# A change to a kernel

A Trainium2 kernel in Tile. Each change is traced through the code before it is run; then its result is given, and at the end why.

## The inputs

From the reference program:

~~~python
D_MODEL = 2048
BATCH = 1
SEQ = 256
DEPTH = 1
ATT_WIDTH = D_MODEL // 2
ATT_HEAD_DIM = 64
ATT_HEADS = ATT_WIDTH // ATT_HEAD_DIM
ATT_KV_HEADS = 4
ATT_KV_WIDTH = ATT_KV_HEADS * ATT_HEAD_DIM
WINDOW = 128
ATT_BLOCK = 128
ML_WIDTH = D_MODEL // 2
ML_HEADS = 4
ML_HEAD_DIM = ML_WIDTH // ML_HEADS
ML_CHUNK = 64
CONV_WIDTH = 4
F_BIAS_LO = 3.0
F_BIAS_HI = 6.0
N_BRANCHES = 2
PEER_HEADS = 8
N_KEYS = 128
N_EXPERTS = N_KEYS * N_KEYS
PEER_KEY_DIM = 128
PEER_TOPK_HALF = 16
PEER_TOPK = 16
PEER_TOKEN_BLOCK = 128
EPS = 1e-6
NEG_INF = -1e30
IN_SIZES = (ATT_WIDTH, ATT_KV_WIDTH, ATT_KV_WIDTH,
            ML_WIDTH, ML_WIDTH, ML_WIDTH, ML_WIDTH, ML_HEADS, ML_HEADS,
            N_BRANCHES * D_MODEL)
IN_WIDTH = sum(IN_SIZES)
F_OFFSET = ATT_WIDTH + 2 * ATT_KV_WIDTH + 4 * ML_WIDTH + ML_HEADS
kernel_name = "hybrid_swa_mlstm_peer_block"
_drawn_inputs = setup_inputs
def setup_inputs(seed: int = 0) -> dict:
    key = jax.random.key(seed)
    ks = jax.random.split(key, 20)
    f32 = jnp.float32
    def nrm(k, shape, scale):
        return jax.random.normal(k, shape, f32) * scale
    Dp = DEPTH
    b_in = nrm(ks[3], (Dp, IN_WIDTH), 0.02)
    b_in = b_in.at[:, F_OFFSET:F_OFFSET + ML_HEADS].add(jnp.linspace(F_BIAS_LO, F_BIAS_HI, ML_HEADS))
    return {
        "x": nrm(ks[0], (BATCH, SEQ, D_MODEL), 1.0),
        "norm_mix_g": 1.0 + nrm(ks[1], (Dp, D_MODEL), 0.02),
        "w_in": nrm(ks[2], (Dp, D_MODEL, IN_WIDTH), D_MODEL ** -0.5),
        "b_in": b_in,
        "conv_w": nrm(ks[4], (Dp, CONV_WIDTH, 2 * ML_WIDTH), CONV_WIDTH ** -0.5),
        "conv_b": nrm(ks[5], (Dp, 2 * ML_WIDTH), 0.02),
        "q_norm_g": 1.0 + nrm(ks[6], (Dp, ATT_HEAD_DIM), 0.02),
        "k_norm_g": 1.0 + nrm(ks[7], (Dp, ATT_HEAD_DIM), 0.02),
        "sinks": nrm(ks[8], (Dp, ATT_HEADS), 0.5),
        "ml_norm_g": 1.0 + nrm(ks[9], (Dp, ML_WIDTH), 0.02),
        "w_proj_att": nrm(ks[10], (Dp, ATT_WIDTH, D_MODEL), ATT_WIDTH ** -0.5),
        "w_proj_ml": nrm(ks[11], (Dp, ML_WIDTH, D_MODEL), ML_WIDTH ** -0.5),
        "w_out": nrm(ks[12], (Dp, D_MODEL, D_MODEL), D_MODEL ** -0.5),
        "norm_ffn_g": 1.0 + nrm(ks[13], (Dp, D_MODEL), 0.02),
        "w_peer_q": nrm(ks[14], (Dp, D_MODEL, PEER_HEADS * 2 * PEER_KEY_DIM), D_MODEL ** -0.5),
        "peer_keys": nrm(ks[15], (Dp, PEER_HEADS, 2, N_KEYS, PEER_KEY_DIM), PEER_KEY_DIM ** -0.5),
        "peer_u": nrm(ks[16], (Dp, N_EXPERTS, D_MODEL), D_MODEL ** -0.5),
        "peer_v": nrm(ks[17], (Dp, N_EXPERTS, D_MODEL), PEER_HEADS ** -0.5),
    }
def setup_inputs(seed=0):
    import zlib
    import numpy as np
    out = dict(_drawn_inputs(seed))
    spreads = {}
    factors = {'norm_mix_g': 2.693,
     'conv_b': 36.402,
     'q_norm_g': 6.733,
     'k_norm_g': 6.597,
     'sinks': 143.628,
     'ml_norm_g': 15.082,
     'norm_ffn_g': 13.741}
    for name, (base, spread) in spreads.items():
        noise = np.random.default_rng([zlib.crc32(name.encode()), seed]).standard_normal(out[name].shape)
        drawn = base * np.exp(spread * noise) if base else spread * noise
        out[name] = __import__('jax').numpy.asarray(drawn.astype(out[name].dtype))
    for name, factor in factors.items():
        out[name] = (out[name] * factor).astype(out[name].dtype)
    return out
~~~

## The kernel

This version passes the check below. Parts that the changes do not touch are left out, as marked.

~~~python
from contextlib import ExitStack
import concourse.bass as bass
import concourse.tile as tile
from concourse import mybir
from concourse._compat import with_exitstack
from concourse.masks import make_identity
F32 = mybir.dt.float32
F32R = mybir.dt.float32r
U32 = mybir.dt.uint32
I32 = mybir.dt.int32
AF = mybir.ActivationFunctionType
OP = mybir.AluOpType
AX = mybir.AxisListType
PSUM = bass.MemoryType.PSUM
DRAM = bass.MemoryType.DRAM
P = 128
T = 256
NT = T // P
D = 2048
KT = D // P
AH, AKV, DH = 16, 4, 64
MH, MD = 4, 256
PH, NK, TOPK = 8, 128, 16
NE = NK
EPS = 1e-6
NEG = -1e30
LOW = -3.0e38
HU = 1024
QU = 512
SP = 32
ND = T - SP
PARTS = P // SP
HD = D // PARTS
@with_exitstack
def hybrid_block_kernel(ctx: ExitStack, tc: tile.TileContext, a, out):
    nc = tc.nc
    V, S, G, PE = nc.vector, nc.scalar, nc.gpsimd, nc.tensor
    cst = ctx.enter_context(tc.tile_pool(name="cst", bufs=1))
    strm = ctx.enter_context(tc.tile_pool(name="strm", bufs=4))
    xx = ctx.enter_context(tc.tile_pool(name="xx", bufs=1))
    dram = ctx.enter_context(tc.tile_pool(name="dram", bufs=1, space=DRAM))
    pmm = ctx.enter_context(tc.tile_pool(name="pmm", bufs=4, space=PSUM))
    psd = ctx.enter_context(tc.tile_pool(name="psd", bufs=4, space=PSUM))
    def pool(stack, name, bufs=1):
        return stack.enter_context(tc.tile_pool(name=name, bufs=bufs, reuse_waits="tile"))
    S.preload_act_table_set("natural_log_exp_and_others")
    ident = cst.tile([P, P], F32, name="ident")
    make_identity(nc, ident)
    ones = cst.tile([P, P], F32, name="ones")
    V.memset(ones, 1.0)
    rb = cst.tile([P, T], F32, name="rb")
    rcol = cst.tile([P, NT], F32, name="rcol")
    gcol = cst.tile([P, 2 * KT], F32, name="gcol")
    nc.sync.dma_start(gcol, a["gcol"])
    def rows(src, n):
        return bass.AP(tensor=src.tensor, offset=src.offset, ap=[[0, P], [1, n]])
    def rsqrt_(dst, src, tmp, n):
        V.tensor_scalar(src, src, 1.0 / n, EPS, op0=OP.mult, op1=OP.add)
        S.activation(dst, src, AF.Ln)
        S.activation(dst, dst, AF.Exp, scale=-0.5)
        V.tensor_mul(tmp, dst, dst)
        V.tensor_mul(tmp, tmp, src)
        V.tensor_scalar(tmp, tmp, -0.5, 1.5, op0=OP.mult, op1=OP.add)
        V.tensor_mul(dst, dst, tmp)
    def sigm(dst, src, nbias=0.0):
        S.activation(dst, src, AF.Exp, scale=-1.0, bias=nbias)
        V.tensor_scalar(dst, dst, 1.0, 1e38, op0=OP.add, op1=OP.min)
        sh = list(dst.shape)
        r = wk.tile(sh, F32, name=f"sr{sh[1]}", bufs=2)
        S.activation(r, dst, AF.Ln)
        S.activation(r, r, AF.Exp, scale=-1.0)
        V.tensor_mul(dst, dst, r)
        V.scalar_tensor_tensor(dst, dst, 2.0, r, op0=OP.subtract, op1=OP.mult, reverse0=True)
    def split(hi, lo, src):
        S.activation(hi, src, AF.Copy)
        V.tensor_sub(lo, src, hi.bitcast(F32))
    def load(src):
        raw = strm.tile([P, HU], F32, name="raw")
        nc.sync.dma_start(raw, src)
        return raw
    def parts_of(raw):
        hi = strm.tile([P, HU], F32R, name="hi", bufs=2)
        lo = strm.tile([P, HU], F32R, name="lo", bufs=2)
        split(hi, lo, raw)
        return hi, lo
    side, later, rows_todo = [], [], []
    pace = [0.0, 0.0]
    row_rate = [0.0]
    def tick():
        f = side.pop(0)
        if callable(f):
            f()
        elif next(f, f) is None:
            side.insert(min(1, len(side)), f)
    def flush():
        while later:
            later.pop(0)()
    def drain():
        flush()
        while side:
            tick()
    def step(parts, consume, rate):
        now = later[:]
        later.clear()
        consume(parts)
        for f in now:
            f()
        pace[0] = min(pace[0] + rate, 4.0)
        while pace[0] >= 1.0 and side:
            pace[0] -= 1.0
            tick()
        if rows_todo:
            pace[1] += row_rate[0]
            if pace[1] >= 1.0:
                pace[1] -= 1.0
                rows_todo.pop(0)()
    def run(units, rate=1.0):
        ready = None
        for u in units:
            nxt = (parts_of(load(u[0])), u[1])
            if ready:
                step(*ready, rate)
            ready = nxt
        if ready:
            step(*ready, rate)
    def ws_units(src, X, evac, kts=KT):
        st = {}
        per = HU // P
        def consume(h):
            def f(parts):
                if h == 0:
                    st["ps"] = pmm.tile([P, QU], F32, name="mm")
                ps = st["ps"]
                hi, lo = parts
                for j in range(per):
                    k = h * per + j
                    w = slice(j * P, (j + 1) * P)
                    PE.matmul(ps, hi[:, w], X[:, k].rearrange("p s t -> p (s t)"), start=(k == 0), stop=False)
                for j in range(per):
                    k = h * per + j
                    w = slice(j * P, (j + 1) * P)
                    PE.matmul(ps[:, :T], lo[:, w], X[:, k, 0], start=False, stop=(k == kts - 1))
                if h == kts // per - 1:
                    evac(ps)
            return f
        return [(src[:, h * HU:(h + 1) * HU], consume(h)) for h in range(kts // per)]
    def wm_units(src, X, evac, pre):
# ... lines 148 to 150 left out
        def consume(h):
            def f(parts):
                if h == 0:
                    st["ps"] = [pmm.tile([P, QU], F32, name="mm") for _ in range(NT)]
                    pre()
                hi, lo = [[part[:, q * QU:(q + 1) * QU] for q in range(per)] for part in parts]
                todo = [(q, t) for q in range(per) for t in range(NT)]
                for q, t in todo:
                    k = h * per + q
                    ts = slice(t * P, (t + 1) * P)
                    PE.matmul(st["ps"][t], xh[:, k, ts], hi[q], start=(k == 0), stop=False)
                    PE.matmul(st["ps"][t], xl[:, k, ts], hi[q], start=False, stop=False)
                for q, t in todo:
                    k = h * per + q
                    ts = slice(t * P, (t + 1) * P)
                    PE.matmul(st["ps"][t], xh[:, k, ts], lo[q], start=False, stop=(k == KT - 1))
                if h == KT // per - 1:
                    for t in range(NT):
                        evac(t, st["ps"][t])
            return f
        return [(src[:, h * HU:(h + 1) * HU], consume(h)) for h in range(KT // per)]
    def total(dst, a_, b_):
        S.activation(dst, b_, AF.Copy)
        V.tensor_add(dst, a_, dst)
    def finish_norm(acc):
        ps = psd.tile([P, QU], F32, name="sd")
        PE.matmul(ps[:, :T], ones, acc, start=True, stop=True)
        nv = wk.tile([P, T], F32, name="nv", tag="b1", bufs=NB["b1"])
        nsc = wk.tile([P, T], F32, name="nsc", tag="b1", bufs=NB["b1"])
        S.activation(nv, ps[:, :T], AF.Copy)
        rsqrt_(rb, nv, nsc, D)
        pc = psd.tile([P, QU], F32, name="sd")
        for t in range(NT):
            PE.transpose(pc[:, t * P:(t + 1) * P], rb[:, t * P:(t + 1) * P], ident)
        V.tensor_copy(rcol, pc[:, 0:T:P])
    x1d = dram.tile([T, D], F32, name="x1d")
    xgd = dram.tile([P, KT, ND], F32, name="xgd")
    exd = dram.tile([SP, PH * TOPK], F32, name="exd")
    X = xx.tile([P, KT, 2, T], F32R, name="X")
    mixer = ExitStack()
    mg = pool(mixer, "mg", 1)
    acol = mg.tile([P, 2 * KT * 6 + 2 * KT], F32, name="acol")
# ... lines 193 to 198 left out
    at = mg.tile([P, KT // 2, 2, T], F32R, name="at")
    mlx = mg.tile([P, KT // 2, 2, T], F32R, name="mlx")
    sqa = mg.tile([P, T], F32, name="sqa")
    wk = pool(mixer, "wk", 2)
    NB = {"b4": 4, "b2": 3, "b1": 6}
    mixs = ExitStack()
    mix = pool(mixs, "mix", 1)
    nbg = mg.tile([P, 2 * KT], F32, name="nbg")
    def load_x(c):
        xt = wk.tile([P, 4, T], F32, name="xt", tag="b4", bufs=NB["b4"])
        nc.sync.dma_start(xt, a["xT"][:, c * 4:(c + 1) * 4])
        return xt
    def norm_x(c):
        xt = xts[c]
        for j in range(4):
            k = c * 4 + j
            sq = wk.tile([P, T], F32, name="sq", tag="b1", bufs=NB["b1"])
# ... lines 216 to 223 left out
            xg = wk.tile([P, T], F32, name="xg", tag="b1", bufs=NB["b1"])
            V.tensor_scalar(xg, xt[:, j], gcol[:, k:k + 1], None, op0=OP.mult)
            split(X[:, k, 0], X[:, k, 1], xg)
    bgt = mix.tile([2 * MH, 1], F32, name="bgt")
    diff = mix.tile([P, P], F32, name="diff")
    tri = mix.tile([P, P], F32, name="tri")
    mskT = mix.tile([P, P], F32, name="mskT")
    msk = mix.tile([P, 2, P], F32, name="msk")
    sel = mix.tile([MH, MH, P], F32, name="sel")
    snk = mix.tile([P, AH], F32, name="snk")
    def mixer_consts():
        nc.sync.dma_start(bgt, a["bgt"])
        G.iota(diff, pattern=[[1, P]], base=0, channel_multiplier=-1, allow_small_or_imprecise_dtypes=True)
        V.tensor_scalar(tri, diff, 0.0, None, op0=OP.is_ge)
        V.tensor_scalar(mskT, diff, 0.0, NEG, op0=OP.is_lt, op1=OP.mult)
        V.tensor_scalar(msk[:, 0], diff, 0.0, NEG, op0=OP.is_le, op1=OP.mult)
        V.tensor_scalar(msk[:, 1], diff, 0.0, NEG, op0=OP.is_gt, op1=OP.mult)
        V.tensor_copy(sel, ident[:MH, :MH].unsqueeze(2).to_broadcast([MH, MH, P]))
        nc.sync.dma_start(snk, rows(a["sinks"], AH))
    gt = mix.tile([P, NT, 2 * MH], F32, name="gt")
    cc = mix.tile([P, 3, MH], F32, name="cc")
    em = mix.tile([P, NT, MH], F32, name="em")
    mr = [mix.tile([MH, 3, P], F32, name=f"mr{i}") for i in range(2)]
    mrow = mr[1]
    def evac_if(ps):
        rows_ = mix.tile([2 * MH, T], F32, name="ifr")
# ... lines 250 to 252 left out
        S.activation(rows_, rows_, AF.Identity, bias=bgt)
        def turn_gates():
            gps = psd.tile([P, QU], F32, name="sd")
            for t in range(NT):
                PE.transpose(gps[:, t * 8:t * 8 + 8], rows_[:, t * P:(t + 1) * P], ident[:2 * MH, :2 * MH])
            V.tensor_copy(gt, gps[:, 0:16].rearrange("p (t g) -> p t g", g=8))
            side.append(gate_chain())
        later.append(turn_gates)
    def gate_chain():
        fg = gt[:, :, 4:8]
        ig = gt[:, :, 0:4]
        lf = mix.tile([P, NT, MH], F32, name="lf")
        lft = mix.tile([P, NT, MH], F32, name="lft")
        V.tensor_scalar(lft, fg, -1.0, None, op0=OP.mult)
        V.tensor_max(lft, lft, fg)
        S.activation(lft, lft, AF.Exp, scale=-1.0)
        S.activation(lft, lft, AF.Ln, bias=1.0)
        V.tensor_scalar(lf, fg, 0.0, None, op0=OP.min)
        V.tensor_sub(lf, lf, lft)
        yield
        bps = psd.tile([P, QU], F32, name="sd")
# ... lines 274 to 276 left out
        bt = mix.tile([P, NT, MH], F32, name="bt")
# ... lines 278 to 281 left out
        cps = psd.tile([P, QU], F32, name="sd")
# ... lines 283 to 286 left out
        r0 = mix.tile([MH, 1], F32, name="r0")
# ... lines 288 to 299 left out
        mps = psd.tile([P, QU], F32, name="sd")
# ... lines 301 to 304 left out
        S.activation(em, em, AF.Exp, scale=-1.0)
    zqk = mix.tile([P, KT, T + 3], F32, name="zqk")
    G.memset(zqk[:, :, 0:3], 0.0)
    mqk = zqk[:, :, 3:]
    def conv(n):
        z = zqk[:, n]
        ac = wk.tile([P, T], F32, name="ac", tag="b1", bufs=NB["b1"])
        S.activation(ac, z[:, 0:T], AF.Identity, bias=cb[:, n:n + 1], scale=cw[:, n, 0:1])
        for j in range(1, 4):
            V.scalar_tensor_tensor(ac, z[:, j:j + T], cw[:, n, j:j + 1], ac, op0=OP.mult, op1=OP.add)
        e = wk.tile([P, T], F32, name="e", tag="b1", bufs=NB["b1"])
        sigm(e, ac)
        V.tensor_mul(mqk[:, n], ac, e)
    def evac_conv(n):
        def f(ps):
            total(mqk[:, n], ps[:, :T], ps[:, T:])
            V.tensor_mul(mqk[:, n], mqk[:, n], rb)
            later.append(lambda: S.activation(mqk[:, n], mqk[:, n], AF.Identity, bias=bz[:, n:n + 1]))
            side.append(lambda: conv(n))
        return f
# ... lines 325 to 347 left out
    units = []
# ... lines 349 to 353 left out
    aqk = mix.tile([P, NT, 1280], F32, name="aqk", tag="aqk")
    av = mix.tile([P, NT, 256], F32, name="av")
    v1 = mix.tile([P, NT, MH, MD + 1], F32, name="v1")
    V.memset(v1[:, :, :, MD:MD + 1], 1.0)
    bt_cur = {}
    def pre_bias(b):
        def f():
            t = wk.tile([P, QU], F32, name="bb")
            nc.sync.dma_start(t, rows(a["bm"][b:b + 1], QU))
            bt_cur[b] = t
        return f
    def evac_wm(b):
        def f(t, ps):
            bb = bt_cur[b]
            def stt(dst, sl):
                V.scalar_tensor_tensor(dst, ps[:, sl] if len(dst.shape) == 2 else
                                       ps[:, sl].rearrange("p (h d) -> p h d", d=MD),
                                       rcol[:, t:t + 1],
                                       bb[:, sl] if len(dst.shape) == 2 else
                                       bb[:, sl].rearrange("p (h d) -> p h d", d=MD),
                                       op0=OP.mult, op1=OP.add)
            if b < 2:
                stt(aqk[:, t, b * QU:(b + 1) * QU], slice(0, QU))
            elif b == 2:
                stt(aqk[:, t, 1024:1280], slice(0, 256))
                stt(av[:, t], slice(256, 512))
            elif b < 5:
                stt(v1[:, t, (b - 3) * 2:(b - 3) * 2 + 2, 0:MD], slice(0, QU))
            else:
                stt(mo[:, t, (b - 5) * QU:(b - 4) * QU], slice(0, QU))
        return f
    units = []
# ... lines 386 to 388 left out
    NQ = AH + AKV
    ss = mix.tile([P, NT, NQ], F32, name="ss")
    sst = mix.tile([P, NT, NQ], F32, name="sst")
    rq = mix.tile([P, NT, NQ], F32, name="rq")
    for t in range(NT):
        for g in range(5):
            sqt = wk.tile([P, 4, DH], F32, name="sq", tag="b1", bufs=NB["b1"])
# ... lines 396 to 399 left out
    qkT = mg.tile([P, AH // 2 + AKV, T], F32, name="qkT", tag="gA")
    qT = qkT[:, 0:AH // 2]
    kT = qkT[:, AH // 2:]
    for t in range(NT):
        ts = slice(t * P, (t + 1) * P)
        for g in range(4):
            src = aqk[:, t, g * 256:(g + 1) * 256].rearrange("p (h d) -> p h d", d=DH)
            V.tensor_mul(src, src, rq[:, t, g * 4:(g + 1) * 4].unsqueeze(2).to_broadcast([P, 4, DH]))
            ps = psd.tile([P, QU], F32, name="sd")
# ... lines 409 to 412 left out
        kd = wk.tile([P, AKV, 2, DH], F32, name="kd", tag="b2", bufs=NB["b2"])
# ... lines 414 to 416 left out
        ps = psd.tile([P, QU], F32, name="sd")
# ... lines 418 to 420 left out
    def attend(t, g):
# ... lines 422 to 424 left out
        s2 = wk.tile([P, 4, T], F32, name="s2", tag="b4", bufs=NB["b4"])
        for hp in range(2):
            ps = psd.tile([P, QU], F32, name="sd")
# ... lines 428 to 439 left out
        mx = wk.tile([P, 3, 4], F32, name="mx")
# ... lines 441 to 452 left out
        po = psd.tile([P, QU], F32, name="sd")
        blocks = range(k0 // P, NT)
        for kb in blocks:
            pt = psd.tile([P, QU], F32, name="sd")
# ... lines 457 to 459 left out
            pT = wk.tile([P, 4, P], F32, name="pT", tag="b2", bufs=NB["b2"])
# ... lines 461 to 471 left out
    mo = mix.tile([P, NT, MH * MD], F32, name="mo", tag="aqk")
    units = []
# ... lines 474 to 477 left out
    mlg = mix.tile([P, MH * MD], F32, name="mlg")
# ... lines 479 to 484 left out
    def mlstm_head(h):
        pm = psd.tile([P, QU], F32, name="sd")
        PE.matmul(pm[:, 0:T], sel[:, h], mrow[:, 0:NT].rearrange("h t q -> h (t q)"), start=True, stop=True)
        yield
        dT = wk.tile([P, 3, P], F32, name="dT")
# ... lines 490 to 494 left out
        ps = psd.tile([P, QU], F32, name="sd")
# ... lines 496 to 503 left out
        sc = MD ** -0.5
# ... lines 505 to 507 left out
        hv = wk.tile([P, NT, MD], F32, name="hv", tag="b2", bufs=NB["b2"])
        sm = wk.tile([P, 4, NT], F32, name="sm")
        yield
        for t in range(NT):
            pn = psd.tile([P, QU], F32, name="sd")
# ... lines 513 to 526 left out
            sq = wk.tile([P, T], F32, name="sq", tag="b1", bufs=NB["b1"])
# ... lines 528 to 533 left out
        pt = psd.tile([P, QU], F32, name="sd")
# ... lines 535 to 541 left out
    gA = mg.tile([P, KT, T], F32, name="gA", tag="gA")
    def sig(dst, ps, n):
        total(dst, ps[:, :T], ps[:, T:])
        V.tensor_mul(dst, dst, rb)
        later.append(lambda: sigm(dst, dst, nbg[:, n:n + 1]))
    def evac_gA(n):
        return lambda ps: sig(gA[:, n], ps, n)
    gm = {}
    def evac_gM(n):
        def f(ps):
            gm[n] = wk.tile([P, T], F32, name="gm", tag="b1", bufs=NB["b1"])
            sig(gm[n], ps, KT + n)
        return f
    def evac_pA(n):
        def f(ps):
            s = wk.tile([P, T], F32, name="pa", tag="b1", bufs=NB["b1"])
            total(s, ps[:, :T], ps[:, T:])
            V.tensor_mul(gA[:, n], s, gA[:, n])
        return f
    def evac_pM(n):
        def f(ps):
            s = wk.tile([P, T], F32, name="pm", tag="b1", bufs=NB["b1"])
            total(s, ps[:, :T], ps[:, T:])
            V.tensor_mul(gm[n], s, gm[n])
            V.tensor_add(gm[n], gm[n], gA[:, n])
            split(mx_[:, n, 0], mx_[:, n, 1], gm[n])
        return f
    units = []
# ... lines 570 to 577 left out
    mx_ = late.tile([P, KT, 2, T], F32R, name="mx_")
    units = []
# ... lines 580 to 587 left out
    X2 = xx.tile([P, KT, 2, T], F32R, name="X")
    stage = {}
    def turn_x1(n, x1, so):
        pt = psd.tile([P, QU], F32, name="sd")
        for t in range(NT):
            PE.transpose(pt[:, t * P:(t + 1) * P], x1[:, t * P:(t + 1) * P], ident)
        V.tensor_copy(so[:, :, (n % 4) * P:(n % 4 + 1) * P],
                      pt[:, 0:T].rearrange("p (t d) -> p t d", d=P))
        if n % 4 == 3:
            c0 = (n - 3) * P
            nc.sync.dma_start(x1d[:, c0:c0 + QU].rearrange("(t p) d -> p t d", p=P), so)
    def evac_out(n):
        def f(ps):
            if n % 4 == 0:
                stage["x"] = wk.tile([P, 4, T], F32, name="xt", tag="b4", bufs=NB["b4"])
                nc.sync.dma_start(stage["x"], a["xT"][:, n:n + 4])
                stage["o"] = wk.tile([P, NT, QU], F32, name="xo", tag="b4", bufs=NB["b4"])
            x1 = stage["x"][:, n % 4]
            V.tensor_add(x1, ps[:, :T], x1)
            V.tensor_add(x1, ps[:, T:], x1)
            sq = wk.tile([P, T], F32, name="sq", tag="b1", bufs=NB["b1"])
            S.activation(sq, x1, AF.Square)
            if n == 0:
                G.tensor_copy(sqa, sq)
            else:
                G.tensor_add(sqa, sqa, sq)
            xg = wk.tile([P, T], F32, name="xg", tag="b1", bufs=NB["b1"])
            V.tensor_scalar(xg, x1, gcol[:, KT + n:KT + n + 1], None, op0=OP.mult)
            split(X2[:, n, 0], X2[:, n, 1], xg)
            S.dma_start(xgd[:, n], xg[:, SP:])
            later.append(lambda so=stage["o"]: turn_x1(n, x1, so))
        return f
    units = []
    for n in range(KT):
        units += ws_units(a["w_o"][n], mx_, evac_out(n))
    run(units)
    flush()
    finish_norm(sqa)
    mixer.close()
    exc = pool(ctx, "exc", 1)
    NS = PH * TOPK
    iot = ones
    G.iota(iot, pattern=[[1, P]], base=0, channel_multiplier=0, allow_small_or_imprecise_dtypes=True)
    gT = exc.tile([P, T], F32, name="gT")
    ngT = exc.tile([P, T], F32, name="ngT")
    i0T = exc.tile([P, T], F32, name="i0T")
    i1T = exc.tile([P, T], F32, name="i1T")
    part = exc.tile([P, 1], F32, name="part")
    for c in range(PARTS):
        V.memset(part[c * SP:(c + 1) * SP], float(c))
    pair = exc.tile([P, SP], F32, name="pair")
    V.tensor_reduce(pair, ident.rearrange("p (c t) -> p t c", c=PARTS), axis=AX.X, op=OP.add)
    NSL = 6
    slab = [exc.tile([P, HD], F32, name=f"slab{j}") for j in range(NSL)]
    NA = 80
    wA = exc.tile([P, NA, ND], F32, name="wA")
    eb = pool(ctx, "eb", 2)
    def load_xg():
        nc.sync.dma_start(wA[:, 0:KT], xgd)
    def norm_xg(c):
        xs = wA[:, 4 * c:4 * c + 4]
        V.tensor_mul(xs, xs, rb[:, SP:].unsqueeze(1).to_broadcast([P, 4, ND]))
    side += [load_xg] + [lambda c=c: norm_xg(c) for c in range(KT // 4)]
    second = []
    tks = ExitStack()
    tk = pool(tks, "tk", 1)
    keysT = tk.tile([P, 2 * PH, NK], F32, name="keysT")
    nc.sync.dma_start(keysT, a["keysT"])
    sc = tk.tile([P, NT, 2 * PH, NK], F32, name="sc")
    st_ = tk.tile([P, NT, 2 * PH, TOPK], F32, name="st_")
    it_ = tk.tile([P, NT, 2 * PH, TOPK], U32, name="it_")
    itf = tk.tile([P, NT, 2 * PH, TOPK], F32, name="itf")
    def top16(vals, ov, oi):
        V.max(out=ov[:, 0:8], in_=vals)
        V.max_index(oi[:, 0:8], ov[:, 0:8], vals)
        V.match_replace(vals, ov[:, 0:8], vals, LOW)
        V.max(out=ov[:, 8:16], in_=vals)
        V.max_index(oi[:, 8:16], ov[:, 8:16], vals)
    def score(n, q):
        p2 = psd.tile([P, QU], F32, name="sd")
        for t in range(NT):
            PE.matmul(p2[:, t * NK:(t + 1) * NK], q[:, t * P:(t + 1) * P], keysT[:, n], start=True, stop=True)
        S.activation(sc[:, :, n], p2[:, 0:NT * NK].rearrange("p (t k) -> p t k", k=NK), AF.Copy)
        for t in range(NT):
            (side, second)[t].append(lambda t=t: top16(sc[:, t, n], st_[:, t, n], it_[:, t, n]))
    def evac_q(n):
        def f(ps):
            q = eb.tile([P, T], F32, name="z")
            total(q, ps[:, :T], ps[:, T:])
            V.tensor_mul(q, q, rb)
            later.append(lambda: score(n, q))
        return f
    W = [wA, None]
    def wv(i):
        return W[0][:, i] if i < NA else W[1][:, i - NA]
    done = {"tok": 0, "e": 0}
    def act_u(i, z):
        k = done["tok"]
        if k < ND:
            S.activation(wv(i)[:, k:], z[:, k:], AF.Gelu)
        if k > 0:
            S.activation(z[:, :k], z[:, :k], AF.Gelu)
            V.tensor_mul(wv(i)[:, :k], wv(i)[:, :k], z[:, :k])
        done["e"] = i + 1
    own = {}
    def u_units(i0, i1):
        st = {}
        per = HU // P
        def consume(i, h):
            def f(parts):
                Xn = own["Xn"]
                if h == 0:
                    st["ps"] = pmm.tile([P, QU], F32, name="mm")
                ps = st["ps"]
                hi, lo = parts
                for j in range(per):
                    k = h * per + j
                    w = slice(j * P, (j + 1) * P)
                    PE.matmul(ps[:, :2 * ND], hi[:, w], Xn[:, k].rearrange("p s t -> p (s t)"),
                              start=(k == 0), stop=False)
                for j in range(per):
                    k = h * per + j
                    w = slice(j * P, (j + 1) * P)
                    PE.matmul(ps[:, :ND], lo[:, w], Xn[:, k, 0], start=False, stop=(k == KT - 1))
                if h == KT // per - 1:
                    z = eb.tile([P, ND], F32, name="z")
                    total(z, ps[:, :ND], ps[:, ND:2 * ND])
                    later.append(lambda: act_u(i, z))
            return f
        return [(a["u"][i][:, h * HU:(h + 1) * HU], consume(i, h)) for i in range(i0, i1) for h in range(KT // per)]
    E0 = 44
    a16 = tk.tile([P, TOPK], F32, name="a16")
    G.iota(a16, pattern=[[1, TOPK]], base=0, channel_multiplier=0, allow_small_or_imprecise_dtypes=True)
    ts_ = tk.tile([P, PH, TOPK], F32, name="ts_")
    po_ = tk.tile([P, PH, TOPK], U32, name="po_")
    ab = tk.tile([P, 2, PH, TOPK], U32, name="ab")
    abf = tk.tile([P, 2, PH, TOPK], F32, name="abf")
    iv = tk.tile([P, 3, NS], F32, name="iv")
    gs = tk.tile([P, 2, PH], F32, name="gs")
    def pick16(t, h):
        cd = tk.tile([P, TOPK, TOPK], F32, name="cd", bufs=2)
        V.tensor_tensor(cd, st_[:, t, 2 * h].unsqueeze(2).to_broadcast([P, TOPK, TOPK]),
                        st_[:, t, 2 * h + 1].unsqueeze(1).to_broadcast([P, TOPK, TOPK]), op=OP.add)
        top16(cd.rearrange("p a b -> p (a b)"), ts_[:, h], po_[:, h])
    def decode(t):
        V.tensor_copy(itf[:, t], it_[:, t])
        V.tensor_scalar(ab[:, 0], po_, 4, None, op0=OP.logical_shift_right)
        V.tensor_scalar(ab[:, 1], po_, 15, None, op0=OP.bitwise_and)
        V.tensor_copy(abf, ab)
    def lookup(t, c, h):
        oh = tk.tile([P, TOPK, TOPK], F32, name="oh", bufs=3)
        V.tensor_tensor(oh, abf[:, c, h].unsqueeze(2).to_broadcast([P, TOPK, TOPK]),
                        a16.unsqueeze(1).to_broadcast([P, TOPK, TOPK]), op=OP.is_equal)
        G.tensor_mul(oh, oh, itf[:, t, 2 * h + c].unsqueeze(1).to_broadcast([P, TOPK, TOPK]))
        V.tensor_reduce(iv[:, c, h * TOPK:(h + 1) * TOPK], oh, axis=AX.X, op=OP.add)
    def gates(t):
        gv = iv[:, 2].rearrange("p (h k) -> p h k", k=TOPK)
        V.tensor_sub(gv, ts_, ts_[:, :, 0:1].to_broadcast([P, PH, TOPK]))
        S.activation(gv, gv, AF.Exp)
        V.tensor_reduce(gs[:, 0], gv, axis=AX.X, op=OP.add)
        V.reciprocal(gs[:, 1], gs[:, 0])
        V.tensor_mul(gv, gv, gs[:, 1].unsqueeze(2).to_broadcast([P, PH, TOPK]))
    def turn(t):
        pi = psd.tile([P, QU], F32, name="sd")
        for c in range(3):
            PE.transpose(pi[:, c * P:(c + 1) * P], iv[:, c], ident)
        V.tensor_copy(i0T[:, t * P:(t + 1) * P], pi[:, 0:P])
        V.tensor_scalar(i1T[:, t * P:(t + 1) * P], pi[:, P:2 * P], -1.0, None, op0=OP.mult)
        V.tensor_copy(gT[:, t * P:(t + 1) * P], pi[:, 2 * P:3 * P])
        V.tensor_scalar(ngT[:, t * P:(t + 1) * P], pi[:, 2 * P:3 * P], -1.0, None, op0=OP.mult)
    keep = tc.keep_in_program_order
    tables = {"u": a["ur"], "v": a["v"].rearrange("e (c d) -> (e c) d", d=HD)}
    def turn_to_grid():
        own["Xn"] = xx.tile([P, KT, 2, ND], F32R, name="X")
        for c in range(KT // 4):
            k = slice(4 * c, 4 * c + 4)
            split(own["Xn"][:, k, 0], own["Xn"][:, k, 1], wA[:, k])
    own["x"] = exc.tile([P, HD], F32, name="ox")
    own["ixf"] = slab[NSL - 2][:, 0:NS]
    own["dots"] = exc.tile([P, NS], F32, name="odots")
    own["ix"] = exc.tile([P, NS], U32, name="oix")
    own["zt"] = exc.tile([P, SP], F32, name="ozt")
    def fetch(table, s):
        ix = own["ix"]
        keep(G.indirect_dma_start(out=slab[s % NSL], out_offset=None, in_=tables[table],
                                  in_offset=bass.IndirectOffsetOnAxis(ap=ix[:, s:s + 1], axis=0)))
    def quarter_rows(dst, src):
        for c in range(PARTS):
            G.dma_start(dst[c * SP:(c + 1) * SP], src[:, c * HD:(c + 1) * HD])
    def own_x():
        quarter_rows(own["x"], x1d[0:SP])
        g = a["grow"]
        quarter_rows(slab[NSL - 1], bass.AP(tensor=g.tensor, offset=g.offset, ap=[[0, SP], [1, D]]))
    def own_index():
        V.tensor_mul(own["x"], own["x"], slab[NSL - 1])
        ef = tk.tile([SP, NS], F32, name="ef")
        V.scalar_tensor_tensor(ef, iv[0:SP, 0], float(NK), iv[0:SP, 1], op0=OP.mult, op1=OP.add)
        G.dma_start(exd, ef)
        for c in range(PARTS):
            G.dma_start(own["ixf"][c * SP:(c + 1) * SP], exd)
    def own_rows():
        V.tensor_scalar(own["ixf"], own["ixf"], float(PARTS), part, op0=OP.mult, op1=OP.add)
        V.tensor_copy(own["ix"], own["ixf"])
        for s in range(NSL):
            fetch("u", s)
        rows_todo.extend([lambda s=s: dot(s) for s in range(NS)])
    def dot(s):
        sl = slab[s % NSL]
        keep(V.scalar_tensor_tensor(sl, sl, 1.0, own["x"], op0=OP.mult, op1=OP.mult,
                                    accum_out=own["dots"][:, s:s + 1]))
        if s + NSL < NS:
            fetch("u", s + NSL)
    def own_weights():
        zt, wt, wgt = own["zt"], slab[0][:, 0:NS], own["dots"]
        zp = psd.tile([P, QU], F32, name="sd")
        PE.matmul(zp[:, 0:SP], own["dots"], pair, start=True, stop=True)
        yield
        V.tensor_mul(zt, zp[:, 0:SP], rb[:, 0:SP])
        S.activation(zt, zt, AF.Gelu)
        V.tensor_mul(wt.rearrange("p (c t) -> p c t", c=PARTS), zt.unsqueeze(1).to_broadcast([P, PARTS, SP]),
                     gT[:, 0:SP].unsqueeze(1).to_broadcast([P, PARTS, SP]))
        yield
        wp = psd.tile([P, QU], F32, name="sd")
        PE.transpose(wp[:, 0:NS], wt, ident)
        V.tensor_copy(wgt, wp[:, 0:NS])
        for s in range(NSL):
            fetch("v", s)
    def add_row(s):
        w = own["dots"][:, s:s + 1]
        if s == 0:
            keep(V.tensor_scalar(own["x"], slab[0], w, None, op0=OP.mult))
        else:
            keep(V.scalar_tensor_tensor(own["x"], slab[s % NSL], w, own["x"], op0=OP.mult, op1=OP.add))
        if s + NSL < NS:
            fetch("v", s + NSL)
    def choose():
        for t in range(NT):
            if t:
                side.extend(second)
            side.extend([lambda t=t, h=h: pick16(t, h) for h in range(PH)])
            side.extend([lambda t=t: decode(t), lambda t=t: gates(t)])
            side.extend([lambda t=t, c=c, h=h: lookup(t, c, h) for c in range(2) for h in range(PH)])
            side.append(lambda t=t: turn(t))
            if t == 0:
                side.extend([own_index] + [lambda: None] * 3 + [own_rows])
        own_x()
    def first(f, u):
        def g(parts):
            f()
            u[1](parts)
        return (u[0], g)
    row_rate[0] = 0.7
    units = []
    for n in range(2 * PH):
        units += ws_units(a["w_pq"][n], X2, evac_q(n))
    ue = u_units(0, E0)
    ue[0] = first(turn_to_grid, ue[0])
    ue[1] = first(choose, ue[1])
    run(units + ue, 0.9)
    drain()
    tks.close()
    wpool = pool(ctx, "wpool", 1)
    W[1] = wpool.tile([P, NE - NA, ND], F32, name="wB")
    TG = 4
    def scatter(t0):
        A = eb.tile([P, TG, NK], F32, name="A")
        B = eb.tile([P, TG, NK], F32, name="B")
        V.tensor_tensor(A, iot.unsqueeze(1).to_broadcast([P, TG, NK]),
                        i0T[:, t0:t0 + TG].unsqueeze(2).to_broadcast([P, TG, NK]), op=OP.is_equal)
        for j in range(TG):
            t = t0 + j
            S.activation(B[:, j], iot, AF.Square, bias=i1T[:, t:t + 1])
            S.activation(B[:, j], B[:, j], AF.Relu, bias=gT[:, t:t + 1], scale=ngT[:, t:t + 1])
        yield
        ps = psd.tile([P, TG, NK], F32, name="sd")
        for j in range(TG):
            PE.matmul(ps[:, j], B[:, j], A[:, j], start=True, stop=True)
        yield
        m = done["e"]
        c0 = t0 - SP
        for s, (lo, hi) in enumerate(((0, NA), (NA, NE))):
            for x0, x1, mul in ((lo, min(max(m, lo), hi), True), (max(min(m, hi), lo), hi, False)):
                if x1 <= x0:
                    continue
                dst = W[s][:, x0 - lo:x1 - lo, c0:c0 + TG].rearrange("p i t -> p t i")
                if mul:
                    V.tensor_mul(dst, ps[:, :, x0:x1], dst)
                else:
                    S.activation(dst, ps[:, :, x0:x1], AF.Copy)
        done["tok"] = c0 + TG
    side += [scatter(t0) for t0 in range(SP, T, TG)]
    run(u_units(E0, NE), 3 * len(side) / (2 * (NE - E0) - 5))
    drain()
    while rows_todo:
        rows_todo.pop(0)()
    NB2 = HU // P
    NR = 8
    EG = 4
    ring = xx.tile([P, NR, 2, ND], F32R, name="X")
    flat = wA.rearrange("p i t -> p (i t)")
    x1 = flat[:, 0:2 * D].rearrange("p (t d) -> p t d", d=D)
    x1s = flat[:, 2 * D:2 * D + HD]
    n0 = P - SP
    oT = [eb.tile([P, 2, ND], F32, name="oT", tag="AB"[j % 2]) for j in range(NB2 // 2)]
    t0 = 2 * D + HD
    outT = [[oT[j // 2][:, j % 2] for j in range(NB2)],
            [flat[:, t0 + j * ND:t0 + (j + 1) * ND] for j in range(NB2)]]
    def load_x1():
        nc.sync.dma_start(x1[0:n0, 0], x1d[SP:P])
        nc.sync.dma_start(x1[:, 1], x1d[P:T])
        for c in range(PARTS):
            nc.sync.dma_start(x1s[c * SP:(c + 1) * SP], x1d[0:SP, c * HD:(c + 1) * HD])
    acc = {}
    def v_consume(i, h):
        def f(parts):
            if i == 0:
                acc[h] = [(psd, pmm)[j % 2].tile([P, QU], F32, name=("sd", "mm")[j % 2]) for j in range(NB2)]
            if i % EG == 0:
                e = slice(i % NR, i % NR + EG)
                src = W[0][:, i:i + EG] if i < NA else W[1][:, i - NA:i - NA + EG]
                split(ring[:, e, 0], ring[:, e, 1], src)
            hi, lo = parts
            both = ring[:, i % NR].rearrange("p s t -> p (s t)")
            for j in range(NB2):
                PE.matmul(acc[h][j][:, :2 * ND], hi[:, j * P:(j + 1) * P], both, start=(i == 0), stop=False)
            for j in range(NB2):
                PE.matmul(acc[h][j][:, :ND], lo[:, j * P:(j + 1) * P], ring[:, i % NR, 0],
                          start=False, stop=(i == NE - 1))
            if i == NE - 1:
                for j in range(NB2):
                    total(outT[h][j], acc[h][j][:, :ND], acc[h][j][:, ND:2 * ND])
        return f
    def finish(q):
        for t in range(NT):
            n = n0 if t == 0 else P
            pt = (psd, pmm)[t].tile([P, QU], F32, name=("sd", "mm")[t])
            for b in range(4):
                src = outT[q // 2][q % 2 * 4 + b]
                PE.transpose(pt[0:n, b * P:(b + 1) * P], src[:, 0:n] if t == 0 else src[:, n0:], ident)
            o = x1[0:n, t, q * QU:(q + 1) * QU]
            V.tensor_add(o, pt[0:n], o)
            nc.sync.dma_start(out[SP:P, q * QU:(q + 1) * QU] if t == 0 else out[P:T, q * QU:(q + 1) * QU], o)
    def own_out():
        V.tensor_add(own["x"], own["x"], x1s)
        for c in range(PARTS):
            nc.sync.dma_start(out[0:SP, c * HD:(c + 1) * HD], own["x"][c * SP:(c + 1) * SP])
    units = [(a["v"][i * P:(i + 1) * P, h * HU:(h + 1) * HU], v_consume(i, h)) for h in range(2) for i in range(NE)]
    ow = own_weights()
    next(ow), next(ow), next(ow, None)
    rows_todo += [lambda s=s: add_row(s) for s in range(NS)]
    row_rate[0] = NS / (len(units) - 12)
    pace[1] = 0.0
    units[NE + 40] = first(load_x1, units[NE + 40])
    units[-3] = first(own_out, units[-3])
    run(units)
    flush()
    assert not rows_todo
    for q in range(4):
        finish(q)
def kernel(**inputs):
    import numpy as np
    import concourse.bacc as bacc
    from concourse.bass_utils import run_bass_kernel_spmd
    z = {k: np.asarray(v)[0] for k, v in inputs.items()}
    cut = np.cumsum([0, 1024, 256, 256, 1024, 1024, 1024, 1024, 4, 4, 4096])
    w, b = z["w_in"], z["b_in"]
    def cols(m, i, j=None):
        return m[..., cut[i]:cut[i + 1 if j is None else j]]
    def stat(m):
        k, n = m.shape
        return np.ascontiguousarray(
            m.reshape(k // P, P, n // P, P).transpose(2, 1, 0, 3)).reshape(n // P, P, k)
    def col(v):
        return v.reshape(-1, P).T
    wt = np.concatenate([cols(w, 0, 3), cols(w, 5, 7)], axis=1)
    bm = np.concatenate([cols(b, 0, 3), cols(b, 5, 7)])
    cw = z["conv_w"]
    acol = np.concatenate([
        col(cols(b, 3, 5)),
        cw.reshape(4, KT, P).transpose(2, 1, 0).reshape(P, KT * 4),
        col(z["conv_b"]),
        col(cols(b, 9)),
        np.tile(z["q_norm_g"], 2)[:, None], np.tile(z["k_norm_g"], 2)[:, None],
        np.zeros((P, 94), np.float32)], axis=1)
    arrays = {
        "xT": z["x"].T.reshape(KT, P, T).transpose(1, 0, 2),
        "gcol": np.concatenate([col(z["norm_mix_g"]), col(z["norm_ffn_g"])], axis=1),
        "acol": acol,
        "w_if": stat(np.pad(cols(w, 7, 9), ((0, 0), (0, P - 8))))[0],
        "bgt": cols(b, 7, 9)[:, None],
        "sinks": z["sinks"][None],
        "mlg": z["ml_norm_g"][None],
        "w_qk": stat(cols(w, 3, 5)),
        "w_g": stat(cols(w, 9)),
        "w_tok": wt.reshape(KT, P, 7, QU).transpose(2, 1, 0, 3).reshape(7, P, KT * QU),
        "bm": bm.reshape(7, QU),
        "w_pa": stat(z["w_proj_att"]),
        "w_pm": stat(z["w_proj_ml"]),
        "w_o": stat(z["w_out"]),
        "w_pq": stat(z["w_peer_q"]),
        "keysT": z["peer_keys"].reshape(2 * PH, NK, P).transpose(2, 0, 1),
        "u": z["peer_u"].reshape(NE, P, KT, P).transpose(0, 3, 2, 1).reshape(NE, P, D),
        "ur": z["peer_u"].reshape(PARTS * NE * P, HD),
        "grow": z["norm_ffn_g"][None],
        "v": z["peer_v"],
    }
    arrays = {k: np.ascontiguousarray(v) for k, v in arrays.items()}
    nc = bacc.Bacc("TRN2", target_bir_lowering=False, num_devices=1)
    aps = {k: nc.dram_tensor(k, v.shape, mybir.dt.from_np(v.dtype), kind="ExternalInput").ap()
           for k, v in arrays.items()}
    o = nc.dram_tensor("out", (T, D), F32, kind="ExternalOutput").ap()
    with tile.TileContext(nc) as tc:
        hybrid_block_kernel(tc, aps, o)
    r = run_bass_kernel_spmd(nc, [arrays], core_ids=[0])
    return r.results[0]["out"].reshape(1, T, D)
~~~

## The check

Each version is built for the chip and then run in the instruction-level simulator with its race detector on. The run must end, and the outputs must be finite and agree with the reference within bounds. A version can fail by a data race, a semaphore race, a deadlock, NaN or inf, wrong values, a read of memory that it has not written, or a refusal by the build. The simulator fills memory that was never written with NaN and refuses most reads of bytes that still belong to an earlier tile. Tile gives a tile its slot at its first write; tiles of one tag take their slots in the order in which the code first writes them, while other ready work may be reordered; a deadlock over slots is found when the kernel is built.

## Change 1, to the kernel above

~~~diff
--- before.py
+++ after.py
@@ -31,6 +31,7 @@
 ND = T - SP
 PARTS = P // SP
 HD = D // PARTS
+ROW = 0.75
 @with_exitstack
 def hybrid_block_kernel(ctx: ExitStack, tc: tile.TileContext, a, out):
     nc = tc.nc
@@ -86,12 +87,15 @@
     side, later, rows_todo = [], [], []
     pace = [0.0, 0.0]
     row_rate = [0.0]
+    def cost(x):
+        return x[0] if isinstance(x, tuple) else 1.0
     def tick():
-        f = side.pop(0)
+        x = side.pop(0)
+        f = x[1] if isinstance(x, tuple) else x
         if callable(f):
             f()
         elif next(f, f) is None:
-            side.insert(min(1, len(side)), f)
+            side.insert(min(1, len(side)), x)
     def flush():
         while later:
             later.pop(0)()
@@ -106,14 +110,15 @@
         for f in now:
             f()
         pace[0] = min(pace[0] + rate, 4.0)
-        while pace[0] >= 1.0 and side:
-            pace[0] -= 1.0
-            tick()
         if rows_todo:
             pace[1] += row_rate[0]
             if pace[1] >= 1.0:
                 pace[1] -= 1.0
+                pace[0] -= ROW
                 rows_todo.pop(0)()
+        while side and pace[0] >= cost(side[0]):
+            pace[0] -= cost(side[0])
+            tick()
     def run(units, rate=1.0):
         ready = None
         for u in units:
@@ -647,11 +652,11 @@
     def norm_xg(c):
         xs = wA[:, 4 * c:4 * c + 4]
         V.tensor_mul(xs, xs, rb[:, SP:].unsqueeze(1).to_broadcast([P, 4, ND]))
-    side += [load_xg] + [lambda c=c: norm_xg(c) for c in range(KT // 4)]
+    side += [(0.1, load_xg)] + [(1.0, lambda c=c: norm_xg(c)) for c in range(KT // 4)]
     second = []
     tks = ExitStack()
     tk = pool(tks, "tk", 1)
-    keysT = tk.tile([P, 2 * PH, NK], F32, name="keysT")
+    keysT = tk.tile([P, 2 * PH, NK], F32, name="keysT", tag="keysT")
     nc.sync.dma_start(keysT, a["keysT"])
     sc = tk.tile([P, NT, 2 * PH, NK], F32, name="sc")
     st_ = tk.tile([P, NT, 2 * PH, TOPK], F32, name="st_")
@@ -669,18 +674,22 @@
             PE.matmul(p2[:, t * NK:(t + 1) * NK], q[:, t * P:(t + 1) * P], keysT[:, n], start=True, stop=True)
         S.activation(sc[:, :, n], p2[:, 0:NT * NK].rearrange("p (t k) -> p t k", k=NK), AF.Copy)
         for t in range(NT):
-            (side, second)[t].append(lambda t=t: top16(sc[:, t, n], st_[:, t, n], it_[:, t, n]))
+            (side, second)[t].append((1.7, lambda t=t: top16(sc[:, t, n], st_[:, t, n], it_[:, t, n])))
     def evac_q(n):
-        def f(ps):
+        def g(ps):
             q = eb.tile([P, T], F32, name="z")
             total(q, ps[:, :T], ps[:, T:])
             V.tensor_mul(q, q, rb)
             later.append(lambda: score(n, q))
-        return f
+        return lambda ps: later.append(lambda: g(ps))
     W = [wA, None]
     def wv(i):
         return W[0][:, i] if i < NA else W[1][:, i - NA]
     done = {"tok": 0, "e": 0}
+    def sum_u(i, ps):
+        z = eb.tile([P, ND], F32, name="z")
+        total(z, ps[:, :ND], ps[:, ND:2 * ND])
+        later.append(lambda: act_u(i, z))
     def act_u(i, z):
         k = done["tok"]
         if k < ND:
@@ -710,36 +719,51 @@
                     w = slice(j * P, (j + 1) * P)
                     PE.matmul(ps[:, :ND], lo[:, w], Xn[:, k, 0], start=False, stop=(k == KT - 1))
                 if h == KT // per - 1:
-                    z = eb.tile([P, ND], F32, name="z")
-                    total(z, ps[:, :ND], ps[:, ND:2 * ND])
-                    later.append(lambda: act_u(i, z))
+                    later.append(lambda: sum_u(i, ps))
             return f
         return [(a["u"][i][:, h * HU:(h + 1) * HU], consume(i, h)) for i in range(i0, i1) for h in range(KT // per)]
-    E0 = 44
+    E0 = 66
     a16 = tk.tile([P, TOPK], F32, name="a16")
     G.iota(a16, pattern=[[1, TOPK]], base=0, channel_multiplier=0, allow_small_or_imprecise_dtypes=True)
     ts_ = tk.tile([P, PH, TOPK], F32, name="ts_")
     po_ = tk.tile([P, PH, TOPK], U32, name="po_")
     ab = tk.tile([P, 2, PH, TOPK], U32, name="ab")
     abf = tk.tile([P, 2, PH, TOPK], F32, name="abf")
+    pf = tk.tile([P, PH, TOPK], F32, name="pf")
     iv = tk.tile([P, 3, NS], F32, name="iv")
     gs = tk.tile([P, 2, PH], F32, name="gs")
+    NC = 4 * TOPK + 12 * 4
     def pick16(t, h):
-        cd = tk.tile([P, TOPK, TOPK], F32, name="cd", bufs=2)
-        V.tensor_tensor(cd, st_[:, t, 2 * h].unsqueeze(2).to_broadcast([P, TOPK, TOPK]),
-                        st_[:, t, 2 * h + 1].unsqueeze(1).to_broadcast([P, TOPK, TOPK]), op=OP.add)
-        top16(cd.rearrange("p a b -> p (a b)"), ts_[:, h], po_[:, h])
+        cd = tk.tile([P, NC], F32, name="cd", bufs=2)
+        s0, s1 = st_[:, t, 2 * h], st_[:, t, 2 * h + 1]
+        for o, a0, a1, nb in ((0, 0, 4, TOPK), (4 * TOPK, 4, TOPK, 4)):
+            n = a1 - a0
+            V.tensor_tensor(cd[:, o:o + n * nb].rearrange("p (a b) -> p a b", b=nb),
+                            s0[:, a0:a1].unsqueeze(2).to_broadcast([P, n, nb]),
+                            s1[:, 0:nb].unsqueeze(1).to_broadcast([P, n, nb]), op=OP.add)
+        top16(cd, ts_[:, h], po_[:, h])
     def decode(t):
         V.tensor_copy(itf[:, t], it_[:, t])
         V.tensor_scalar(ab[:, 0], po_, 4, None, op0=OP.logical_shift_right)
-        V.tensor_scalar(ab[:, 1], po_, 15, None, op0=OP.bitwise_and)
+        V.tensor_scalar(ab[:, 1], po_, 2, None, op0=OP.logical_shift_right)
         V.tensor_copy(abf, ab)
-    def lookup(t, c, h):
-        oh = tk.tile([P, TOPK, TOPK], F32, name="oh", bufs=3)
-        V.tensor_tensor(oh, abf[:, c, h].unsqueeze(2).to_broadcast([P, TOPK, TOPK]),
-                        a16.unsqueeze(1).to_broadcast([P, TOPK, TOPK]), op=OP.is_equal)
-        G.tensor_mul(oh, oh, itf[:, t, 2 * h + c].unsqueeze(1).to_broadcast([P, TOPK, TOPK]))
-        V.tensor_reduce(iv[:, c, h * TOPK:(h + 1) * TOPK], oh, axis=AX.X, op=OP.add)
+        V.tensor_copy(pf, po_)
+        fa, fb = abf[:, 0], abf[:, 1]
+        V.scalar_tensor_tensor(fa, fb, -12.0, fa, op0=OP.add, op1=OP.max)
+        V.scalar_tensor_tensor(fb, fa, -16.0, pf, op0=OP.mult, op1=OP.add)
+        V.scalar_tensor_tensor(pf, fa, -4.0, pf, op0=OP.mult, op1=OP.add)
+        V.scalar_tensor_tensor(fb, pf, -48.0, fb, op0=OP.add, op1=OP.max)
+    HG = PH // 2
+    def lookup(t, c, g):
+        hs = slice(g * HG, (g + 1) * HG)
+        sh = [P, HG, TOPK, TOPK]
+        oh = own["oh"][:, g]
+        V.tensor_tensor(oh, abf[:, c, hs].unsqueeze(3).to_broadcast(sh),
+                        a16.unsqueeze(1).unsqueeze(1).to_broadcast(sh), op=OP.is_equal)
+        src = itf[:, t].rearrange("p (h c) k -> p c h k", c=2)[:, c, hs]
+        G.tensor_mul(oh, oh, src.unsqueeze(2).to_broadcast(sh))
+        yield
+        V.tensor_reduce(iv[:, c, g * HG * TOPK:(g + 1) * HG * TOPK], oh, axis=AX.X, op=OP.add)
     def gates(t):
         gv = iv[:, 2].rearrange("p (h k) -> p h k", k=TOPK)
         V.tensor_sub(gv, ts_, ts_[:, :, 0:1].to_broadcast([P, PH, TOPK]))
@@ -793,7 +817,7 @@
         rows_todo.extend([lambda s=s: dot(s) for s in range(NS)])
     def dot(s):
         sl = slab[s % NSL]
-        keep(V.scalar_tensor_tensor(sl, sl, 1.0, own["x"], op0=OP.mult, op1=OP.mult,
+        (V.scalar_tensor_tensor(sl, sl, 1.0, own["x"], op0=OP.mult, op1=OP.mult,
                                     accum_out=own["dots"][:, s:s + 1]))
         if s + NSL < NS:
             fetch("u", s + NSL)
@@ -815,35 +839,38 @@
     def add_row(s):
         w = own["dots"][:, s:s + 1]
         if s == 0:
-            keep(V.tensor_scalar(own["x"], slab[0], w, None, op0=OP.mult))
+            (V.tensor_scalar(own["x"], slab[0], w, None, op0=OP.mult))
         else:
-            keep(V.scalar_tensor_tensor(own["x"], slab[s % NSL], w, own["x"], op0=OP.mult, op1=OP.add))
+            (V.scalar_tensor_tensor(own["x"], slab[s % NSL], w, own["x"], op0=OP.mult, op1=OP.add))
         if s + NSL < NS:
             fetch("v", s + NSL)
     def choose():
+        own["oh"] = tk.tile([P, 2, HG, TOPK, TOPK], F32, name="oh", tag="keysT")
         for t in range(NT):
             if t:
                 side.extend(second)
-            side.extend([lambda t=t, h=h: pick16(t, h) for h in range(PH)])
-            side.extend([lambda t=t: decode(t), lambda t=t: gates(t)])
-            side.extend([lambda t=t, c=c, h=h: lookup(t, c, h) for c in range(2) for h in range(PH)])
-            side.append(lambda t=t: turn(t))
+            side.extend([(1.9, lambda t=t, h=h: pick16(t, h)) for h in range(PH)])
+            side.extend([(2.6, lambda t=t: decode(t)), (0.9, lambda t=t: gates(t))])
+            side.extend([(1.2, lookup(t, c, g)) for c in range(2) for g in range(2)])
+            side.append((1.3, lambda t=t: turn(t)))
             if t == 0:
-                side.extend([own_index] + [lambda: None] * 3 + [own_rows])
+                side.extend([(1.0, own_index)] + [(1.0, lambda: None)] * 3 + [(0.5, own_rows)])
         own_x()
     def first(f, u):
         def g(parts):
             f()
             u[1](parts)
         return (u[0], g)
-    row_rate[0] = 0.7
+    row_rate[0] = 0.5
+    dve_order = tc.manual_schedule(engines={mybir.EngineType.DVE})
+    dve_order.__enter__()
     units = []
     for n in range(2 * PH):
         units += ws_units(a["w_pq"][n], X2, evac_q(n))
     ue = u_units(0, E0)
     ue[0] = first(turn_to_grid, ue[0])
-    ue[1] = first(choose, ue[1])
-    run(units + ue, 0.9)
+    ue[2] = first(choose, ue[2])
+    run(units + ue, 1.0)
     drain()
     tks.close()
     wpool = pool(ctx, "wpool", 1)
@@ -869,14 +896,17 @@
             for x0, x1, mul in ((lo, min(max(m, lo), hi), True), (max(min(m, hi), lo), hi, False)):
                 if x1 <= x0:
                     continue
-                dst = W[s][:, x0 - lo:x1 - lo, c0:c0 + TG].rearrange("p i t -> p t i")
+                dst = W[s][:, x0 - lo:x1 - lo, c0:c0 + TG]
+                src = ps[:, :, x0:x1].rearrange("p t i -> p i t")
                 if mul:
-                    V.tensor_mul(dst, ps[:, :, x0:x1], dst)
+                    V.tensor_mul(dst, src, dst)
                 else:
-                    S.activation(dst, ps[:, :, x0:x1], AF.Copy)
+                    S.activation(dst, src, AF.Copy)
         done["tok"] = c0 + TG
-    side += [scatter(t0) for t0 in range(SP, T, TG)]
-    run(u_units(E0, NE), 3 * len(side) / (2 * (NE - E0) - 5))
+    side += [(0.7, scatter(t0)) for t0 in range(SP, T, TG)]
+    left = 2 * (NE - E0) - 6
+    row_rate[0] = len(rows_todo) / left
+    run(u_units(E0, NE), (ROW * len(rows_todo) + 2.1 * len(side)) / left)
     drain()
     while rows_todo:
         rows_todo.pop(0)()
@@ -898,14 +928,16 @@
         for c in range(PARTS):
             nc.sync.dma_start(x1s[c * SP:(c + 1) * SP], x1d[0:SP, c * HD:(c + 1) * HD])
     acc = {}
+    def split_w(i):
+        e = slice(i % NR, i % NR + EG)
+        src = W[0][:, i:i + EG] if i < NA else W[1][:, i - NA:i - NA + EG]
+        split(ring[:, e, 0], ring[:, e, 1], src)
     def v_consume(i, h):
         def f(parts):
             if i == 0:
                 acc[h] = [(psd, pmm)[j % 2].tile([P, QU], F32, name=("sd", "mm")[j % 2]) for j in range(NB2)]
-            if i % EG == 0:
-                e = slice(i % NR, i % NR + EG)
-                src = W[0][:, i:i + EG] if i < NA else W[1][:, i - NA:i - NA + EG]
-                split(ring[:, e, 0], ring[:, e, 1], src)
+            if i % EG == 1:
+                split_w((i - 1 + EG) % NE)
             hi, lo = parts
             both = ring[:, i % NR].rearrange("p s t -> p (s t)")
             for j in range(NB2):
@@ -934,6 +966,7 @@
     units = [(a["v"][i * P:(i + 1) * P, h * HU:(h + 1) * HU], v_consume(i, h)) for h in range(2) for i in range(NE)]
     ow = own_weights()
     next(ow), next(ow), next(ow, None)
+    split_w(0)
     rows_todo += [lambda s=s: add_row(s) for s in range(NS)]
     row_rate[0] = NS / (len(units) - 12)
     pace[1] = 0.0
@@ -944,6 +977,7 @@
     assert not rows_todo
     for q in range(4):
         finish(q)
+    dve_order.__exit__(None, None, None)
 def kernel(**inputs):
     import numpy as np
     import concourse.bacc as bacc
~~~

### Trace

1. Hunks in order.
   - `ROW`, `cost`, `tick` and `step`: `side` entries may be `(cost, f)`, and a row is popped before the side work.
   - `load_xg`, `norm_xg` and the top-16 entries become tuples. `keysT` gets tag `keysT`.
   - `evac_q` and `sum_u` evacuate `pmm` one step later. `E0` goes 44 to 66.
   - `pf` is new. `pick16` has 112 candidates, `decode` is rewritten, and `lookup` is a generator over `own["oh"]` (tag `keysT`).
   - `dot` and `add_row` lose `keep`. `choose` moves to `ue[2]`. `manual_schedule` covers DVE.
   - `scatter` walks its store in (i, t) order. Rates change.
   - `split_w` runs at i%4==1 and once before the last run.

2. Pacing. The largest cost is 2.6 and the cap is 4.0, so no entry is stuck. A generator goes back as `x`, still a tuple, and `callable(f)` tests the unwrapped value. Entries left as bare functions cost 1.0, as before. A negative `pace[0]` only delays, and `drain` empties whatever remains.

3. Are the `norm_xg` entries run before `turn_to_grid` reads `wA[:, k]`? They head `side` and cost 4.1 in all. Thirty-two steps at rate 1.0 come before `ue[0]`, so they are emitted long before.

4. Does the deferred evacuation overrun `pmm` or bind the wrong tile? Unit 31 appends `g(ps)` with its own `ps`. The `ue[0]` step consumes, taking one new bank, then runs `g(15)`, which queues `score(15)`. The `ue[1]` step runs `score(15)` and queues `sum_u(0, ps)`. `ue[2]` runs `sum_u(0)` and `ue[3]` runs `act_u(0)`. At most two `pmm` banks are held of four. The `z` tag (2 slots) has q(15), z0, z1 with each finished before its second successor. In `drain`, `flush` keeps popping, so the chain `sum_u(65)`, `act_u(65)` is completed.

5. Is `keysT` still read once `oh` takes its slot? The last read is the matmul in `score(15)`, emitted in step `ue[1]`. `choose` runs inside the consume of `ue[2]`, and the first `oh` write is later still. Sizes agree: 16*128 = 2048 words against 2*4*16*16 = 2048. All 16 entries of `second` also exist when `side.extend(second)` runs. Had `choose` stayed at `ue[1]`, its consume would precede `score(15)`; the move closes this.

6. Candidate set. The pair (a, b) has (a+1)(b+1)-1 dominators, so a top-16 pair needs (a+1)(b+1) <= 16. For a >= 4 that gives b <= 2, inside `nb` = 4; for a < 4 all 16 b are kept. The order stays a-major, so lower positions win ties as before. `NC` = 64+48 = 112, and the second block ends at 64+12*4 = 112, so every word `V.max` reads is written.

7. Decode by hand.
   - p=0: fa=max(0-12,0)=0; fb=0; pf=0; fb=max(-48,0)=0.
   - p=48: fa=max(12-12,3)=3; fb=0; pf=36; fb=max(-12,0)=0.
   - p=63: fa=max(3,3)=3; fb=15; pf=51; fb=max(3,15)=15.
   - p=64: fa=max(4,4)=4; fb=0; pf=48; fb=0.
   - p=111: p>>2=27, fa=max(15,6)=15; fb=111-240=-129; pf=51; fb=max(3,-129)=3.
   
   All five match a=4+(p-64)//4 and b=(p-64)%4 in the second block. fb is consumed before it is overwritten. Values are small integers, exact in fp32. `pf` is written by `V.tensor_copy(pf, po_)` first.

8. `lookup` pairing. `[L0,L1,L2,L3,turn]`: L0 starts and goes behind L1; L1 starts and goes behind L0; L0 then L1 finish; L2 and L3 do the same; `turn` follows. Group g uses `oh[:, g]`, so two live generators hold different halves. L2's write to half 0 comes after L0's reduce in emission, and both are accesses to one tile that Tile orders. `itf` viewed "p (h c) k" is index 2h+c, as the old code used. `own_index` reads `iv` before the t=1 gates rewrite it.

9. Operand legality. The broadcasts have three free dims; the Trainium skill gives the tensor-tensor layout three 3-D patterns with channels counted separately, so they fit. G works on SBUF only. The reduce takes [P,4,16,16] to a flat [P,64], 64 results each; whether the builder insists on a [P,4,16] view is not printed. That remains a small build risk.

10. Does dropping `keep` leave rows unordered? `dot(s)` and `fetch(s+6)` touch the same `slab` tile, so the write after read is tracked. DVE order is now the emitted order under `manual_schedule`. Could that order deadlock? It needs a tile whose successor in a slot is emitted before its last access; steps 4, 5 and 8 found none. A/B in `scatter` hold two interleaved pairs in two slots.

11. `E0`=66 stays below `NA`=80, so `W[1]` is not indexed while None. The second run has 124 steps, `left`=118; leftover rows are popped by the `while`. `scatter` and `act_u` still agree through `done["e"]` and `done["tok"]`, both set where the work is emitted. The new `dst` [P,n,4] and `src` "p i t" match; one input is PSUM, which is allowed.

12. Ring. `split_w(0)` fills slots 0-3 before i=0. At i=1 it fills 4-7 (rows 4-7). At i=5 rows 8-11 go to 0-3 after readers 0-3. At i=77 rows 80-83 come from `W[1]` offset 0. At i=125 in h=0, `split_w(0)` refills 0-3 for h=1, after readers 120-123.

13. At i=125 in h=1 the same call reads `flat[:, 0:896]`, after `load_x1` (h=1, i=40) put `x1` there. Are those bytes unwritten? Partitions 96-127 of `x1[:, 0]` keep old `wA` weights, finite and within the same tile. The result lands in ring slots that nobody reads. Useless but harmless. `load_x1` overwrites rows 0-20 only, split for h=1 by i=17.

14. Space falls: three 1 KiB `oh` buffers go, `cd` shrinks, and `pf` adds 512 bytes.

15. Weighing. Hidden lines do not bear on these changes. The riskiest new access is `oh` in the slot of `keysT`, closed by `ue[2] = first(choose, ue[2])` after `score(15)`. What is left is builder behaviour, namely the flat reduce output and manual DVE order. A pass is the likelier forecast.

Verdict before the run: it passes the check (chance of passing: 80 in 100).

### Result

The version passed the check. It also gave the right result on a Trainium2 chip.

## Why change 1 passed

A near version read memory that it had not written, or went out of bounds:

~~~text
RuntimeError: Attempt to read data for sbuf tensor st__6815 (id: 999) accessed memory that's potentially conflicting with
  - v1_1193 (line 361, id: 193)
~~~

From that version to this one:

~~~diff
--- before.py
+++ after.py
@@ -870,5 +870,5 @@
     ue = u_units(0, E0)
     ue[0] = first(turn_to_grid, ue[0])
-    ue[1] = first(choose, ue[1])
+    ue[2] = first(choose, ue[2])
     run(units + ue, 1.0)
     drain()
~~~

The easiest place to break is the hand-over from scoring to choosing. Each score now arrives one step later, because `evac_q` returns `lambda ps: later.append(lambda: g(ps))`. The last `w_pq` unit queues `g`; step `ue[0]` runs it and queues `score(15)`; step `ue[1]` runs `score(15)`, but only after its consume, since `step` calls `consume(parts)` before `for f in now`.

`ue[2] = first(choose, ue[2])` therefore runs `choose` when all sixteen entries of `side` and `second` exist. `tick` and `drain` then emit every `top16` ahead of the `pick16` that reads it.

With `ue[1]`, `choose` ran before `score(15)`. The t=0 entry for n=15 was appended behind the already queued `pick16` calls, and the t=1 entry entered `second` after `side.extend(second)`, so it never reached `side`. `pick16(t, 7)` then read `st_[:, t, 15]` unwritten. The near version's message fits: a read of `st_` met bytes still held by `v1`. It does not name the reader; likely it is `pick16` for t=0, h=7.

The rule, from the check and the message, is that the simulator refuses most reads of bytes still belonging to an earlier tile, this read of `st_` among them. That the order fails at `ue[1]` comes from the code.

The trace in hindsight. The forecast was right. Step 5 decided it: all entries of `second` exist at `ue[2]`, and at `ue[1]` the consume would precede `score(15)`.

Step 7, "All five match a=4+(p-64)//4": only p=64 and p=111 lie in the second block; the other three match a=p//16, b=p%16. Step 8, "before the t=1 gates rewrite it": `own_index` reads `iv[:, 0]` and `iv[:, 1]`, which the t=1 `lookup` rewrites; `gates` writes `iv[:, 2]`. Step 15, `oh` "closed by `ue[2]`": even at `ue[1]`, `score(15)` is emitted in that step before any `lookup` writes `oh`. The line protects `st_`.

The result settles step 9's flat reduce output and step 10's manual DVE order, both open builder guesses.

To carry over. When a change defers a producer by one step of a software queue, recount in which step its last item is queued, and check that the code which copies or extends that queue runs after it.
